# Two-layer mixer with product-key expert lookup for prompt and sample rows

A Trainium2 kernel in raw Bass, and a series of changes to it. Each change is traced through the code, then its result is given.

The kernel keeps residual rows in `X` (slots 1 to 4 for prompt tiles, slot 0 for the samples) and normed rows in `H`. A list of pieces (norms, projections, attention or pooling, key scores) is walked by all engines but Pool in one order, and `psum_jobs` fixes the bank and use number of each PSUM job. Each layer has 33 tasks: 16 experts per row for each of 4 tiles and 8 heads, then one sample task of 8 steps. For a task, Pool gathers `peer_u` and `peer_v` rows, the vector engine searches the keys and takes the products, the scalar engine computes the gates' exponentials and Gelus and the diagonals, and the tensor engine accumulates in banks 6 and 7 (layer 1's sample task: banks 0 and 1). Counting semaphores such as `u_freed`, `v_freed`, `bank_full` and `bank_emptied` order the engines.

## The inputs

The reference program's inputs, by name, type and shape:

~~~text
x_prompt: float32 [1, 512, 1024]
x_sample: float32 [8, 1, 1024]
state_conv: float32 [1, 8, 2, 512]
state_win_k: float32 [1, 8, 1024, 8, 64]
state_win_v: float32 [1, 8, 1024, 8, 64]
state_pool: float32 [1, 8, 15, 1024]
norm_mix: float32 [2, 1024]
w_in_ab: float32 [1, 1024, 3072]
conv_w: float32 [1, 3, 512]
w_out_ab: float32 [1, 1024, 1024]
pool_w: float32 [1, 4, 256, 256]
pool_b: float32 [1, 4, 256]
pool_scale: float32 [1, 1024]
norm_ffn: float32 [2, 1024]
peer_wq: float32 [2, 1024, 2048]
peer_subkeys: float32 [2, 8, 2, 128, 128]
peer_u: float32 [2, 16384, 1024]
peer_v: float32 [2, 16384, 1024]
norm_final: float32 [1024]
~~~

## The kernel

This version passes the check below. Parts that the changes do not touch are left out, as marked.

~~~python
import concourse.bass as bass
from concourse import mybir
from concourse.alu_op_type import AluOpType as ALU
from contextlib import ExitStack
import math
f32 = mybir.dt.float32
u32 = mybir.dt.uint32
i32 = mybir.dt.int32
ACT = mybir.ActivationFunctionType
AX = mybir.AxisListType
P = 128
D = 1024
KD = D // P
SEQ = 512
T = SEQ // P
B = 8
L = 2
NH = 8
HD = 64
DA = NH * HD
CA = DA // P
PAST = 1024
PH = 8
HC = 2 * PH
NK = 128
NE = NK * NK
TOP = 16
EPS = 1e-6
NEG = -1e30
LOWEST = -3.0e38
POOL_W = (2, 4, 8, 16)
NG = len(POOL_W)
GW = D // NG
PS = max(POOL_W) - 1
WC = P
NW = 3
BT = T // 2
BN = BT * P
HT_N = BN + B
NB = 5
ACC_BANK = 6
ROW_BANK = 4
U_SLOTS = 5
V_SLOTS = 8
DIAGS = 4
SETS = 4
PAIRS = TOP // 2
LOW = PH * B
SAMPLE_ROWS = 65
LOC = (P, P, SAMPLE_ROWS)
TASKS = T * PH + 1
NORMS = ((1, 2, 0), (1, 2, 0), (3, 4), (3, 4), (1, 2), (1, 2), (3, 4, 0), (3, 4, 0), (1,), (2,), (3,), (4,), (0,))
FINAL = 8
def has_sample(l, b):
    return (l, b) in ((0, 0), (1, 1))
def pieces(l, b):
    out = []
    e = 4 * l + 2 * b
    def norm(e):
        out.extend([(("squares", e), 2), (("normed", e), 2)])
# ... lines 61 to 67 left out
    if (l, b) == (0, 0):
# ... lines 69 to 77 left out
        out.append((("own",), 1))
        for kind in ("attend", -1), ("exp", 0), ("count", 0):
            out.append(((kind[0], b, kind[1]), 1))
        gated = [("p", b, kind, c) for kind in "cxb" for c in range(CA)]
        for m in range(BT * NH + 1):
            out.append((("attend", b, m), 0.9))
            out.append((("exp", b, m + 1), 0.9))
            if m < 8:
                out.append((gated[m], 2.8))
            elif 8 < m < 13:
                out.append((gated[m - 1], 2.8))
            out.append((("count", b, m + 1), 0.9))
            if m < 8:
                out.append((("qrep", m), 1))
            elif m == 8:
                out.append((("tails", b), 1))
                out.append((("weights",), 1))
            else:
                out.append((("so", m - 9), 1))
        out.append((("gathered",), 1))
        for c in range(KD):
            out.append((("wo", b, c), 2.8))
        for half in range(2):
            for j in range(BT):
                out.append((("wt", b, j, half), 1))
            if b == 0:
                out.append((("wt", b, "s", half), 1))
    elif l == 0:
        transposed(e)
        for kind in "qk":
# ... lines 108 to 154 left out
EARLY = 4
def opening():
    todo = pieces(0, 0)
    n = [piece for piece, _ in todo].index(("sc", 0, 0, EARLY - 1)) + 1
    return [piece for piece, _ in todo[:n]], todo[n:]
AHEAD = TOP // 2
HALF = TOP // 2
def searched_at(task):
    return (task - 1) * TOP - AHEAD
# ... lines 164 to 184 left out
AGENDA = agenda()
# ... lines 186 to 192 left out
CLOSING = closing()
def is_sample(tau):
    return tau % TASKS == T * PH
def steps(tau):
    return PAIRS if is_sample(tau) else TOP
def first(tau):
    return tau * TOP - tau // TASKS * (TOP - PAIRS)
def places(tau, k):
    n = TOP // steps(tau)
    return range(k * n, (k + 1) * n)
def jobs_of(piece):
    kind = piece[0]
    if kind in ("hT", "p", "v", "kn", "wo", "wt", "skT", "pp", "pps", "pl", "q", "sc"):
        return [piece]
    if kind == "small":
        return [("conv_state",), ("conv_w",)]
    if kind == "own":
        return [("kns",), ("qns",)]
    if kind == "tails":
        return [("us",)] if piece[1] == 0 else [("utail",)]
    if kind == "attend":
        b, m = piece[1:]
        out = []
        if m + 1 < BT * NH:
            out.append(("s", b, m + 1))
        if 0 <= m < BT * NH:
            out.append(("pT", b, m))
        if m >= 1 and (m - 1) % NH == NH - 1:
            out.append(("yT", b, (m - 1) // NH))
        return out
    if kind in ("qrep", "so"):
        return [piece]
    if kind == "weights":
        return [("ssT",), ("spT",)]
    return []
def all_pieces():
    return [piece for l in range(L) for b in range(2) for piece, _ in pieces(l, b)]
def chunk_list():
    return [piece for piece in all_pieces() if piece[0] in ("p", "v", "wo", "q")]
def psum_jobs():
    names = [job for piece in all_pieces() for job in jobs_of(piece)]
    cut = names.index(("hT", 3, 0, 0))
    uses, jobs = [0] * NB, {}
    at = -1
    for i, name in enumerate(names):
        at = (at + 1) % (NB if i < cut else NB - 1)
        jobs[name] = (at, uses[at])
        uses[at] += 1
    return jobs
def build(nc, x_prompt, x_sample, state_conv, state_win_k, state_win_v, state_pool, norm_mix, w_in_ab,
          conv_w, w_out_ab, pool_w, pool_b, pool_scale, norm_ffn, peer_wq, peer_subkeys, peer_u, peer_v,
          norm_final, y_prompt, y_sample, conv_prompt, conv_sample, win_k_prompt, win_k_sample,
          win_v_prompt, win_v_sample, pool_prompt, pool_sample):
    JOBS = psum_jobs()
    ctx = ExitStack()
    with ctx:
        def sb(name, shape, dt=f32):
            return ctx.enter_context(nc.sbuf_tensor(name, shape, dt))
        def sem(name):
            return ctx.enter_context(nc.semaphore(name))
        X = sb("X", [P, T + 1, D])
        H = sb("H", [P, (T + 1) * D])
        Hv = H[:, :].rearrange("p (s d) -> p s d", d=D)
        HT = sb("HT", [P, KD, HT_N])
        SC = sb("SC", [P, T * HC * NK + 2 * NK])
        RING = sb("RING", [P, (U_SLOTS + V_SLOTS) * D])
        WCH = sb("WCH", [P, NW, KD, WC])
        KT = sb("KT", [P, CA, SEQ])
        VN = sb("VN", [P, T, DA])
        YT = sb("YT", [P, KD, HT_N])
        SKT = sb("SKT", [P, HC, NK])
        G = sb("G", [P, D])
        hrep = sb("hrep", [P, D])
        ident = sb("ident", [P, P])
        COUNT = sb("COUNT", [P, T, P])
        MASKED = sb("MASKED", [P, T, P])
        POOL_CUR = sb("POOL_CUR", [P, NG, P])
        POOL_PREV = sb("POOL_PREV", [P, NG, P])
        POOL_FIRST = sb("POOL_FIRST", [P, NG, P])
        POOL_STATE_M = sb("POOL_STATE_M", [P, NG, B])
        POOL_NEW_M = sb("POOL_NEW_M", [P, NG, B])
# ... lines 274 to 288 left out
        W = sb("W", [P, 4 * 2 * NK])
# ... lines 290 to 311 left out
        KV = 3 * DA
# ... lines 313 to 327 left out
        UW = BN + 2
# ... lines 329 to 333 left out
        Y = SC[:, o:o + 2 * DA].rearrange("p (a n) -> p a n", a=2)
        S = H[:, 3 * D:4 * D].rearrange("p (a n) -> p a n", a=2)
        PT = H[:, 4 * D:5 * D].rearrange("p (a n) -> p a n", a=2)
# ... lines 337 to 355 left out
        POOL_STEPS = 8 + 5 * NG
# ... lines 357 to 359 left out
        SP_ = SC[:, o:o + 2 * P + SAMPLE_ROWS]
        o += 2 * P + SAMPLE_ROWS
        SPT = SC[:, o:o + 3 * B * NH].rearrange("p (t n) -> p t n", t=3)
        assert o + 3 * B * NH <= T * HC * NK
        CHUNKS = chunk_list()
        PSUM = ctx.enter_context(nc.psum_tensor("PSUM", [P, 8, 512], f32))
# ... lines 366 to 402 left out
        sexp_ready = sem("sexp_ready")
        u_landed = [sem(f"u_landed{s}") for s in range(U_SLOTS)]
        v_landed = [sem(f"v_landed{s}") for s in range(V_SLOTS)]
        prev_saved = sem("prev_saved")
        u_freed = sem("u_freed")
        v_freed = sem("v_freed")
        idx_ready = sem("idx_ready")
        cs_ready = sem("cs_ready")
        gates_exp = sem("gates_exp")
        gelu_done = sem("gelu_done")
        gate_ready = sem("gate_ready")
        diag_ready = sem("diag_ready")
        acc_added = sem("acc_added")
        def bank(name):
            return PSUM[:, JOBS[name][0], :]
        def wait_full(eng, name):
            b, use = JOBS[name]
            eng.wait_ge(bank_full[b], use + 1)
        def emptied(ins, name):
            ins.then_inc(bank_emptied[JOBS[name][0]], 1)
        def wait_emptied(eng, name):
            b, use = JOBS[name]
            eng.wait_ge(bank_emptied[b], use + 1)
        def task(l, i, h):
            return l * TASKS + i * PH + h
        def sample_task(l):
            return l * TASKS + T * PH
        def unit(l, n):
            return l * (T + 1) + n
        def rows_by(e, n=None):
            return sum(len(slots) for slots in NORMS[:e]) + (len(NORMS[e]) if n is None else n)
# ... lines 434 to 439 left out
        def _(sp):
            stores = [0]
            def store(out, src):
                stores[0] += 16
                sp.dma_start(out, src).then_inc(stored, 16)
# ... lines 445 to 454 left out
                sp.dma_start(WCH[:, n % NW, :, :], src).then_inc(w_loaded[n % NW], 16)
            def load_norm(e):
                if e:
                    sp.wait_ge(rows_normed, rows_by(e - 1))
                src = norm_final.unsqueeze(0) if e == FINAL else (norm_ffn if e % 2 else norm_mix)[e // 4:e // 4 + 1, :]
                sp.dma_start(G[:], src.to_broadcast([P, D])).then_inc(g_loaded, 16)
            def load_own(n):
                sp.dma_start(kv[64:65, n % 2, 2, :], (k_s if n < B else v_s)[n % B:n % B + 1, :]).then_inc(kv_loaded[n % 2], 16)
            def load_kv(n):
                b, a = n % B, n % 2
                cache = state_win_k if n < B else state_win_v
                if n >= 2:
                    if n - 2 < B:
                        sp.wait_ge(k_scored, n - 1)
                    else:
                        wait_full(sp, ("so", n - 2 - B))
                sp.dma_start(kv[:, a, 0, :], cache[0, b, PAST - P:PAST, :]).then_inc(kv_loaded[a], 16)
                sp.dma_start(kv[:, a, 1, :], cache[0, b, PAST - 4 * P:PAST, :].rearrange("(r s) n -> r s n", s=4)[:, 0, :]).then_inc(kv_loaded[a], 16)
                sp.dma_start(kv[0:64, a, 2, :], cache[0, b, :, :].rearrange("(r s) n -> r s n", s=16)[:, 0, :]).then_inc(kv_loaded[a], 16)
                if n >= 2:
                    load_own(n)
            def front(piece):
                kind = piece[0]
                if piece in CHUNKS and CHUNKS.index(piece) + NW < len(CHUNKS):
                    wait_full(sp, piece)
                    load_chunk(CHUNKS.index(piece) + NW)
                if kind == "normed":
                    load_norm(piece[1] + 1)
                if kind == "v" and piece[2] == CA - 1:
                    for c in range(CA):
                        wait_emptied(sp, ("v", piece[1], c))
                    for t in range(BT * piece[1], BT * piece[1] + BT):
                        store(win_v_prompt[0, t * P:(t + 1) * P, :], VN[:, t, :])
                if kind == "kn":
                    t = piece[1] * BT + piece[2]
                    wait_emptied(sp, piece)
                    sp.dma_start(win_k_prompt[0, t * P:(t + 1) * P, :], Y[:, t % 2, :]).then_inc(kstage_stored[t % 2], 16)
                if kind == "own":
                    wait_emptied(sp, ("kns",))
                    for c in range(CA):
                        wait_emptied(sp, ("v", 0, c))
                    load_own(0)
                    load_own(1)
                if kind == "qrep":
                    load_kv(piece[1] + 2)
                if kind == "so" and piece[1] + 2 < B:
                    load_kv(B + piece[1] + 2)
                if piece == ("tails", 0):
                    wait_emptied(sp, ("us",))
                    for out, src in ((win_k_sample[0, :, PAST - 1, :], k_s), (win_v_sample[0, :, PAST - 1, :], v_s),
                                     (conv_sample[0, :, 1, :], unew)):
                        sp.dma_start(out, src[0:B, :]).then_inc(own_stored, 16)
                if piece == ("tails", 1):
                    wait_emptied(sp, ("utail",))
                    sp.dma_start(conv_prompt[0, 0, :, :], utail[0:2, :]).then_inc(tail_stored, 16)
                if kind == "sc" and has_sample(*piece[1:3]) and piece[3] % 2 == 1:
                    h = piece[3] // 2
                    wait_emptied(sp, piece)
                    for at in (0, LOW):
                        sp.dma_start(sc64[at + h * B:at + (h + 1) * B, :], sc_s[0:B, h % 2, :, :].rearrange("p c k -> p (c k)")).then_inc(sample_moved[h % 2], 16)
                if kind == "scored" and has_sample(*piece[1:3]):
                    for h in range(2 * PH):
                        sp.dma_start(hrep[h * B:(h + 1) * B, :], Hv[0:B, 0, :]).then_inc(hrep_moved, 16)
                if piece == ("squares", 4):
                    wait_emptied(sp, ("yT", 1, BT - 1))
                    wait_full(sp, ("q", 0, 1, HC - 1))
                    sp.wait_ge(stored, stores[0])
                    sp.dma_start(sk_nat1, peer_subkeys[1]).then_inc(sk_loaded, 16)
                    sp.dma_start(poolw, pool_w[0]).then_inc(pool_loaded, 16)
                    sp.dma_start(pscale, pool_scale[0:1, :].to_broadcast([P, D])).then_inc(pool_loaded, 16)
                    sp.dma_start(pbias, pool_b.rearrange("o g n -> o (g n)").to_broadcast([P, D])).then_inc(pool_loaded, 16)
                if piece == ("squares", 6):
                    wait_full(sp, ("q", 1, 0, HC - 1))
                    sp.dma_start(pstate[0:B * PS, :], state_pool[0].rearrange("b j n -> (b j) n")).then_inc(state_loaded, 16)
                if piece == ("normed", 6):
                    sp.dma_start(pool_prompt[0, 0, :, :], Hv[P - PS:P, T, :]).then_inc(pool_stored, 16)
                    sp.dma_start(pool_sample[0, :, PS - 1, :], Hv[0:B, 0, :]).then_inc(pool_stored, 16)
            for t in range(BT):
                sp.dma_start(X[:, t + 1, :], x_prompt[0, t * P:(t + 1) * P, :]).then_inc(x_loaded, 16)
            sp.wait_ge(consts, 1)
            sp.dma_start(X[0:B, 0, :], x_sample.rearrange("b s d -> (b s) d")).then_inc(x_loaded, 16)
            load_norm(0)
            for n in range(NW):
                load_chunk(n)
            sp.dma_start(conv_rows, conv_w[0].rearrange("i (c p) -> (i c) p", p=P)).then_inc(small_loaded, 16)
            sp.dma_start(conv_st_rows, state_conv[0].rearrange("b j n -> (b j) n")).then_inc(small_loaded, 16)
            sp.dma_start(sk_nat0, peer_subkeys[0]).then_inc(sk_loaded, 16)
            sp.wait_ge(kv_cleared, 1)
            load_kv(0)
            load_kv(1)
            for t in range(BT, T):
                sp.dma_start(X[:, t + 1, :], x_prompt[0, t * P:(t + 1) * P, :]).then_inc(x2_loaded, 16)
            store(conv_sample[0, :, 0, :], state_conv[0, :, 1, :])
            store(pool_sample[0, :, 0:PS - 1, :], state_pool[0, :, 1:PS, :])
            for piece in all_pieces():
                front(piece)
# ... lines 551 to 563 left out
        def _(pool):
            made = [0]
            def step(ins):
                made[0] += 1
                ins.then_inc(pool_consts, 1)
                pool.wait_ge(pool_consts, made[0])
            def keep(ap, base, cm, pattern, fill=0.0, op=ALU.is_ge):
                step(nc.gpsimd.affine_select(out=ap, in_=ap, compare_op=op, fill=fill, base=base,
                                             pattern=pattern, channel_multiplier=cm))
# ... lines 573 to 593 left out
            for src, out in ((state_win_k, win_k_sample), (state_win_v, win_v_sample)):
                for b in range(B):
                    wait_full(pool, pace[n])
                    if n >= 2:
                        pool.wait_ge(cache_copied[n % 2], 16 * (n // 2))
                    pool.dma_start(out[0, b, 0:PAST - 1, :].rearrange("r n -> (r n)").rearrange("(a n) -> a n", a=P),
                                   src[0, b, 1:PAST, :].rearrange("r n -> (r n)").rearrange("(a n) -> a n", a=P)
                                   ).then_inc(cache_copied[n % 2], 16)
                    n += 1
            def gather(rows, slots, table, landed, tau, k):
                use = first(tau) + k
                at = pidx[:, k:k + 1] if is_sample(tau) else idx[:, tau % SETS, k:k + 1]
                pool.indirect_dma_start(
                    rows[:, use % slots, :], None, table.rearrange("l e d -> (l e) d"),
                    bass.IndirectOffsetOnAxis(ap=at, axis=0),
                ).then_inc(landed[use % slots], 16)
            def gather_u(tau, k):
                pool.wait_ge(u_freed, first(tau) + k + 1)
                gather(u_rows, U_SLOTS, peer_u, u_landed, tau, k)
            def gather_v(tau, k):
                if k % 2 == 0:
                    pool.wait_ge(v_freed, first(tau) + k + 2)
                gather(v_rows, V_SLOTS, peer_v, v_landed, tau, k)
            pool.wait_ge(idx_ready, 1)
            for k in range(TOP):
                gather_u(0, k)
            for tau in range(L * TASKS):
                follows = tau + 1 < L * TASKS
                if follows:
                    pool.wait_ge(idx_ready, tau + 2)
                for place in range(TOP):
                    if follows and place in [places(tau + 1, k)[0] for k in range(steps(tau + 1))]:
# ... lines 626 to 629 left out
        def _(pe):
            opened = []
            def open_bank(name):
# ... lines 633 to 635 left out
                if use:
                    pe.wait_ge(bank_emptied[b], use)
                return PSUM[:, b, :]
            def close_bank(ins, name):
                ins.then_inc(bank_full[JOBS[name][0]], 1)
            def transposes(name, width, pieces):
# ... lines 642 to 645 left out
                close_bank(last, name)
            def chunks(row, n=4):
                return [row[:, c * P:(c + 1) * P] for c in range(n)]
            def wait_rows(l, b, e):
                for j in range(BT):
                    for half in range(2):
                        wait_emptied(pe, ("hT", e, j, half))
                if has_sample(l, b):
                    wait_emptied(pe, ("hT", e, "s", 0))
            def across(piece, width, rows=HT):
                w = wait_chunk(pe, piece)
                out = open_bank(piece)
# ... lines 658 to 660 left out
                close_bank(last, piece)
            def along(piece, rows, tiles, sample):
                w = wait_chunk(pe, piece)
                out = open_bank(piece)
# ... lines 665 to 723 left out
            def sample_output(b):
                if b == 0:
                    wait_emptied(pe, ("spT",))
                pe.wait_ge(kv_loaded[b % 2], 64 * (B // 2 + b // 2 + 1))
                out = open_bank(("so", b))
                for c in range(3):
# ... lines 730 to 775 left out
            def front(piece):
# ... lines 777 to 867 left out
                if kind == "sc":
# ... lines 869 to 871 left out
                    for j in range(BT + has_sample(l, b)):
                        m = P if j < BT else B
                        last = nc.tensor.matmul(out[0:m, j * P:(j + 1) * P], qp[:, hc % 2, j * P:j * P + m],
                                                SKT[:, hc, :], start=True, stop=True)
                    close_bank(last, piece)
            def accumulate(k, tau, n, out_n, opens, closes, bank0=ACC_BANK):
                use = first(tau) + k
                pe.wait_ge(v_landed[use % V_SLOTS], 16 * (use // V_SLOTS + 1))
                pe.wait_ge(diag_ready, use + 1)
                for half in range(2):
                    last = nc.tensor.matmul(PSUM[0:out_n, bank0 + half, :], diag[0:n, k % DIAGS, 0:out_n],
                                            v_rows[0:n, use % V_SLOTS, half * 512:(half + 1) * 512],
                                            start=opens and k == 0, stop=closes and k == steps(tau) - 1,
                                            skip_group_check=True)
                last.then_inc(v_freed, 1)
            def tile_unit(l, i):
                if unit(l, i):
                    pe.wait_ge(acc_added, unit(l, i))
                for h in range(PH):
                    for k in range(TOP):
                        accumulate(k, task(l, i, h), P, P, h == 0, h == PH - 1)
                        for piece in AGENDA.get(task(l, i, h) * TOP + k, ()):
                            front(piece)
# ... lines 895 to 916 left out
        def _(act):
            def copy_out(name, out, src, scale=1.0):
                wait_full(act, name)
                emptied(nc.scalar.activation(out, src, ACT.Copy, scale=scale), name)
            def wide(name, n=4, width=P):
                return bank(name)[:, 0:n * width].rearrange("p (c n) -> p c n", c=n)
            def two_tiles(piece, n=P):
                return bank(piece)[:, 0:BT * n].rearrange("p (t n) -> p t n", t=BT)
            def attend(b, m):
                n = BT * NH
                if m >= 1:
                    w = (b * BT + (m - 1) // NH + 1) * P
                    if m >= 3:
                        act.wait_ge(y_done, b * n + m - 2)
                    copy_out(("pT", b, m - 1), PT[:, (m - 1) % 2, 0:w], bank(("pT", b, m - 1))[:, 0:w])
                if (m >= 2 and (m - 2) % NH == NH - 1) or m == n:
                    j = (m - 2) // NH
                    copy_out(("yT", b, j), YT[:, CA:2 * CA, j * P:(j + 1) * P], wide(("yT", b, j)))
            def exponentials(b, m):
                w = (b * BT + m // NH + 1) * P
                act.wait_ge(max_ready, b * BT * NH + m + 1)
                nc.scalar.activation(S[:, m % 2, 0:w], S[:, m % 2, 0:w], ACT.Exp,
                                     bias=negm[:, m % 2:m % 2 + 1]).then_inc(exp_ready, 1)
            def front(piece):
                kind = piece[0]
                if kind == "squares":
                    act.wait_ge(squares_ready, piece[1] + 1)
                    nc.scalar.activation(rstd[:], ss[:], ACT.Sqrt).then_inc(root_ready, 1)
                if kind == "hT":
# ... lines 946 to 952 left out
                if kind == "p" and piece[2] in "cqk":
                    b, k, c = piece[1:]
                    big, small, scale = {"c": (uT[:, c, 2:UW], c_s, 1.0), "q": (qT[:, c, :], qT_s, HD ** -0.5),
                                         "k": (KT[:, c, b * BN:(b + 1) * BN], kT_s, 1.0)}[k]
                    wait_full(act, piece)
                    last = nc.scalar.activation(big, bank(piece)[:, 0:BN], ACT.Copy, scale=scale)
                    if b == 0:
                        last = nc.scalar.activation(small[:, c, :], bank(piece)[:, BN:HT_N], ACT.Copy, scale=scale)
                    emptied(last, piece)
                if kind == "v":
                    b, c = piece[1:]
                    cols = slice(c * P, (c + 1) * P)
                    wait_full(act, piece)
                    last = nc.scalar.activation(VN[:, b * BT:(b + 1) * BT, cols], two_tiles(piece), ACT.Copy)
                    if b == 0:
# ... lines 968 to 986 left out
                if kind == "weights":
                    act.wait_ge(smax_ready, 1)
                    nc.scalar.activation(SP_[0:B * NH, :], bank(("ssT",))[0:B * NH, 0:2 * P + SAMPLE_ROWS], ACT.Exp,
                                         bias=snegm[0:B * NH, 0:1]).then_inc(sexp_ready, 1)
# ... lines 991 to 995 left out
                if kind == "q":
                    l, b, hc = piece[1:]
                    if hc >= 2:
                        wait_full(act, ("sc", l, b, hc - 2))
                    w = HT_N if has_sample(l, b) else BN
                    copy_out(piece, qp[:, hc % 2, 0:w], bank(piece)[:, 0:w])
            def gates(par, tau):
                act.wait_ge(cs_ready, tau + 1)
                nc.scalar.activation(ex[:, par, :], cs[:, par, :], ACT.Exp, bias=ncs[:, par:par + 1],
                                     accum_out=exsum[:, par:par + 1]).then_inc(gates_exp, 1)
            def activate(tau, half):
                n = steps(tau) // 2
                part = slice(half * n, (half + 1) * n)
                act.wait_ge(u_freed, first(tau) + (half + 1) * n + U_SLOTS)
                nc.scalar.activation(act_h[:, tau % SETS, part], dots[:, tau % SETS, part], ACT.Gelu).then_inc(gelu_done, 1)
            def diagonal(tau, k):
                if 2 * k % steps(tau) == 0:
                    act.wait_ge(gate_ready, 2 * tau + 2 * k // steps(tau) + 1)
                selector, n = (sel_b[:], B) if is_sample(tau) else (ident[:], P)
                act.wait_ge(v_freed, first(tau) + k + 1 + V_SLOTS - DIAGS)
                nc.scalar.activation(diag[:, k % DIAGS, 0:n], selector, ACT.Copy,
                                     scale=gate[:, tau % SETS, k:k + 1]).then_inc(diag_ready, 1)
            def between(tau, place):
                if place == 1:
                    activate(tau, 1)
                    if tau + 1 < L * TASKS:
                        gates((tau + 1) % SETS, tau + 1)
                for piece in CLOSING.get((tau, place), ()):
                    front(piece)
                if place == 9 and tau + 1 < L * TASKS:
                    activate(tau + 1, 0)
                if tau or place:
                    for piece in AGENDA.get(tau * TOP + place - 1, ()):
                        front(piece)
# ... lines 1030 to 1043 left out
        def _(dve):
            chain = {"n": 0}
            def step(ins):
                chain["n"] += 1
                ins.then_inc(dve_chain, 1)
                dve.wait_ge(dve_chain, chain["n"])
            V = nc.vector
            def squares(e):
# ... lines 1052 to 1057 left out
                dve.wait_ge(dve_chain, chain["n"])
                V.tensor_scalar(ss[:], ss[:], 1.0 / D, EPS, ALU.mult, ALU.add).then_inc(squares_ready, 1)
            def normed_rows(e):
                dve.wait_ge(root_ready, e + 1)
                step(V.reciprocal(rstd[:], rstd[:]))
                dve.wait_ge(g_loaded, 16 * (min(e, FINAL) + 1))
                for s in NORMS[e]:
                    n = P if s else B
# ... lines 1066 to 1070 left out
            step(V.memset(sc64[:], 0.0))
            V.memset(RING[:, 0:2 * KV], 0.0).then_inc(kv_cleared, 1)
            dve.wait_ge(pool_consts, 8)
            t0 = S[:, 0, :].rearrange("p (a b) -> p a b", a=T)
# ... lines 1075 to 1104 left out
            def sample_placed(l):
                for n in range(2):
                    dve.wait_ge(sample_moved[n], 16 * PH * (l + 1))
            def conv_consts():
                wait_full(dve, ("conv_state",))
# ... lines 1110 to 1164 left out
            def counted(b, m):
# ... lines 1166 to 1169 left out
                V.tensor_tensor_reduce(out=S[:, m % 2, 0:n], in0=S[:, m % 2, 0:n],
                                       in1=COUNT[:, T - 1 - t:T, :].rearrange("p a b -> p (a b)"), scale=1.0, scalar=0.0,
                                       op0=ALU.mult, op1=ALU.add, accum_out=den[:, t % 2, h:h + 1]).then_inc(probs_ready, 1)
            def attention_normed(t):
                dve.wait_ge(probs_ready, (t + 1) * NH)
# ... lines 1175 to 1185 left out
            def sample_scored(b):
                dve.wait_ge(kv_loaded[b % 2], 64 * (b // 2 + 1))
                wait_full(dve, ("qrep", b))
                if b:
# ... lines 1190 to 1193 left out
                V.tensor_reduce(S_all[:, :, b, :], prod.rearrange("p (t h d) -> p t h d", t=3, h=NH), AX.X,
                                ALU.add).then_inc(k_scored, 1)
            def sample_weights():
                R = B * NH
                NS = 2 * P + SAMPLE_ROWS
# ... lines 1199 to 1220 left out
            def sample_gathered():
                dve.wait_ge(sy_done, B)
                V.tensor_copy(YT[:, CA:2 * CA, BN:HT_N],
                              PSUM[:, 6, 0:CA * B].rearrange("p (c b) -> p c b", c=CA)).then_inc(sy_moved, 1)
            def projected(b, j, half):
                piece = ("wt", b, j, half)
# ... lines 1227 to 1244 left out
            def key_scores(l, b, hc):
# ... lines 1246 to 1250 left out
                if has_sample(l, b):
                    if h >= 2 or l:
                        dve.wait_ge(sample_moved[h % 2], 32 * (PH // 2 * l + h // 2))
                    last = V.tensor_copy(sc_s[0:B, h % 2, hc % 2, :], bank(piece)[0:B, BN:BN + NK])
                emptied(last, piece)
            def front(piece):
                kind = piece[0]
                if kind == "squares":
                    if piece[1] == 2:
                        dve.wait_ge(x2_loaded, 16 * BT)
                    if piece[1] == 3:
                        dve.wait_ge(tail_stored, 16)
                    if piece[1] == 7:
                        dve.wait_ge(pool_stored, 32)
                    squares(piece[1])
                if kind == "normed":
                    normed_rows(piece[1])
                    if piece[1] == 0:
                        pool_matrices()
                if kind == "small":
                    conv_consts()
                if kind == "p" and piece[2] == "x":
                    conv_input(piece[1], piece[3])
                if kind == "p" and piece[2] == "b":
                    convolved(piece[1], piece[3])
                if kind == "attend":
                    attend(*piece[1:])
                if kind == "count" and piece[2] < BT * NH:
                    counted(*piece[1:])
                if kind == "qrep":
                    sample_scored(piece[1])
                if kind == "weights":
                    sample_weights()
                if kind == "so":
                    sample_output(piece[1])
                if kind == "gathered":
                    sample_gathered()
                if kind == "wt":
                    projected(*piece[1:])
                if kind == "pl":
                    pool_added(*piece[1:])
                if piece == ("mixed", 0):
                    dve.wait_ge(rows_normed, rows_by(4))
                    V.tensor_copy(prev_rows, Hv[:, BT, :]).then_inc(prev_saved, 1)
                    dve.wait_ge(prev_saved, 1)
                if kind == "sc":
                    key_scores(*piece[1:])
            def search(part, src, st, offset, paired):
                sums = cand.rearrange("p (a b) -> p a b", a=TOP)
                sc = src.rearrange("p (c k) -> p c k", c=2)
                if part == 0:
                    step(V.max(sv[:, 0, 0:8], sc[:, 0, :]))
                if part == 1:
                    step(V.max_index(si[:, 0, 0:8], sv[:, 0, 0:8], sc[:, 0, :]))
                    step(V.match_replace(scw[:, 0, :], sv[:, 0, 0:8], sc[:, 0, :], LOWEST))
                if part == 2:
                    step(V.max(sv[:, 0, 8:16], scw[:, 0, :]))
                    step(V.max_index(si[:, 0, 8:16], sv[:, 0, 8:16], scw[:, 0, :]))
                if part == 3:
                    step(V.max(sv[:, 1, 0:8], sc[:, 1, :]))
                    step(V.max_index(si[:, 1, 0:8], sv[:, 1, 0:8], sc[:, 1, :]))
                if part == 4:
                    step(V.match_replace(scw[:, 1, :], sv[:, 1, 0:8], sc[:, 1, :], LOWEST))
                    step(V.max(sv[:, 1, 8:16], scw[:, 1, :]))
                if part == 5:
                    step(V.max_index(si[:, 1, 8:16], sv[:, 1, 8:16], scw[:, 1, :]))
                    step(V.tensor_tensor(sums, sv[:, 0, :].unsqueeze(2).to_broadcast([P, TOP, TOP]),
                                         sv[:, 1, :].unsqueeze(1).to_broadcast([P, TOP, TOP]), ALU.add))
                if part == 6:
                    step(V.max(cs[:, st, 0:8], cand))
                    step(V.max_index(ci[:, 0:8], cs[:, st, 0:8], cand))
                if part == 7:
                    step(V.match_replace(candw, cs[:, st, 0:8], cand, LOWEST))
                    step(V.max(cs[:, st, 8:16], candw))
                if part == 8:
                    V.tensor_scalar(ncs[:, st:st + 1], cs[:, st, 0:1], -1.0, None, ALU.mult).then_inc(cs_ready, 1)
                    step(V.max_index(ci[:, 8:16], cs[:, st, 8:16], candw))
                if part == 9:
                    step(V.tensor_scalar(cij[:, 0, :], ci[:], 4, None, ALU.logical_shift_right))
                    step(V.tensor_scalar(cij[:, 1, :], ci[:], TOP - 1, None, ALU.bitwise_and))
                    step(V.tensor_copy(cijf[:], cij[:]))
                if part == 10:
                    step(V.tensor_copy(sif[:], si[:]))
                    step(V.tensor_tensor(onehot[:], cijf[:].unsqueeze(3).to_broadcast([P, 2, TOP, TOP]),
                                         iota16[:].unsqueeze(1).unsqueeze(1).to_broadcast([P, 2, TOP, TOP]), ALU.is_equal))
                if part == 11:
                    step(V.tensor_tensor(onehot[:], onehot[:], sif[:].unsqueeze(2).to_broadcast([P, 2, TOP, TOP]), ALU.mult))
                if part == 12:
                    step(V.tensor_reduce(picked[:], onehot[:], AX.X, ALU.add))
                    step(V.tensor_scalar(picked[:, 0, :], picked[:, 0, :], float(NK), float(offset), ALU.mult, ALU.add))
                if part == 13 and paired:
                    V.tensor_tensor(pidx[0:LOW, :], pairs(picked[:, 0, :], True), pairs(picked[:, 1, :], True), ALU.add)
                    V.tensor_tensor(pidx[LOW:P, :], pairs(picked[:, 0, :], False), pairs(picked[:, 1, :], False),
                                    ALU.add).then_inc(idx_ready, 1)
                elif part == 13:
                    V.tensor_tensor(idx[:, st, :], picked[:, 0, :], picked[:, 1, :], ALU.add).then_inc(idx_ready, 1)
            def product(tau, row, k):
                round_, s = divmod(first(tau) + k, U_SLOTS)
                dve.wait_ge(u_landed[s], 16 * (round_ + 1))
                V.tensor_tensor_reduce(out=u_rows[:, s, :], in0=u_rows[:, s, :], in1=row, scale=1.0, scalar=0.0,
                                       op0=ALU.mult, op1=ALU.add,
                                       accum_out=dots[:, tau % SETS, k:k + 1]).then_inc(u_freed, 1)
            def pairs(ap, low):
                return ap.rearrange("p (j two) -> p j two", two=2)[0:LOW, :, 0] if low else \
                    ap.rearrange("p (j two) -> p j two", two=2)[LOW:P, :, 1]
            def weigh(tau, half):
                st, n = tau % SETS, steps(tau) // 2
                part = slice(half * n, (half + 1) * n)
                if half == 0:
                    dve.wait_ge(gates_exp, tau + 1)
                    step(V.reciprocal(rsum[:, tau % 2:tau % 2 + 1], exsum[:, st:st + 1]))
                    if is_sample(tau):
                        V.tensor_copy(pex[0:LOW, :], pairs(ex[:, st, :], True))
                        step(V.tensor_copy(pex[LOW:P, :], pairs(ex[:, st, :], False)))
                weights = pex[:, part] if is_sample(tau) else ex[:, st, part]
                dve.wait_ge(gelu_done, 2 * tau + half + 1)
                V.scalar_tensor_tensor(out=gate[:, st, part], in0=weights, scalar=rsum[:, tau % 2:tau % 2 + 1],
                                       in1=act_h[:, st, part], op0=ALU.mult, op1=ALU.mult).then_inc(gate_ready, 1)
            Xf = X[:, :, :].rearrange("p s d -> p (s d)")
            def add_unit(tau, at, n=P, bank0=ACC_BANK):
                dve.wait_ge(v_freed, V_SLOTS + first(tau))
                for half in range(2):
                    rows = Xf[0:n, at + half * 512:at + half * 512 + 512]
                    last = V.tensor_tensor(rows, PSUM[0:n, bank0 + half, :], rows, ALU.add)
                last.then_inc(acc_added, 1)
            NT = 2 * NK
            def search_step(at):
                n, part = divmod(at, TOP)
                l, place = divmod(n, TASKS)
                if n >= L * TASKS:
                    return
                if part == 0:
                    if place == T * PH:
                        sample_placed(l)
                    elif place % (BT * PH) < PH:
                        h = place % PH
                        wait_emptied(dve, ("sc", l, place // (BT * PH), 2 * h))
                        wait_emptied(dve, ("sc", l, place // (BT * PH), 2 * h + 1))
                search(part, SC[:, place * NT:(place + 1) * NT], n % SETS, l * NE, place == T * PH)
            def between(tau, k):
                if k == 2 and tau:
                    weigh(tau - 1, 1)
                if k == 10:
                    weigh(tau, 0)
                search_step((tau + 1) * TOP + k + AHEAD)
                for piece in AGENDA.get((tau - 1) * TOP + k - 1, ()):
                    front(piece)
                for piece in CLOSING.get((tau - 1, k), ()):
                    front(piece)
            def tile_unit(l, i):
                source = Hv[:, i + 1, :]
                if l or i >= BT:
                    wait_emptied(dve, [name for name in JOBS if JOBS[name][0] == ROW_BANK][-1])
                    dve.wait_ge(u_freed, first(task(l, i, 0)) + U_SLOTS)
                    step(V.tensor_copy(row, source))
                    source = row
                for h in range(PH):
                    tau = task(l, i, h)
                    for k in range(TOP):
                        product(tau, source, k)
                        between(tau, k)
                    if h == 0 and i:
                        add_unit(tau, i * D)
                    elif h == 0 and l:
                        add_unit(tau, 0, B)
            dve.wait_ge(x_loaded, 16 * (BT + 1))
            for piece in opening()[0]:
# ... lines 1418 to 1423 left out
                if piece[0:3] == ("sc", 0, 0) and piece[3] >= 1:
                    for at in range(6 * (piece[3] - 1), 6 * piece[3] if piece[3] + 1 < EARLY else TOP):
                        search_step(at)
            for at in range(TOP, TOP + AHEAD):
                search_step(at)
            for l in range(L):
                for i in range(T):
                    tile_unit(l, i)
                tau = sample_task(l)
                dve.wait_ge(hrep_moved, 32 * PH * (l + 1))
                dve.wait_ge(u_freed, first(tau) + U_SLOTS)
                step(V.tensor_copy(row, hrep[:]))
                for k in range(PAIRS):
                    product(tau, row, k)
                    for place in places(tau, k):
                        between(tau, place)
                if l == L - 1:
                    weigh(tau, 1)
                add_unit(sample_task(l), T * D)
            dve.wait_ge(acc_added, unit(1, T))
# ... lines 1444 to 1449 left out
_INS = ["x_prompt", "x_sample", "state_conv", "state_win_k", "state_win_v", "state_pool", "norm_mix", "w_in_ab",
        "conv_w", "w_out_ab", "pool_w", "pool_b", "pool_scale", "norm_ffn", "peer_wq", "peer_subkeys", "peer_u",
        "peer_v", "norm_final"]
_OUTS = [("y_prompt", (1, SEQ, D)), ("y_sample", (B, 1, D)), ("conv_prompt", (1, 1, 2, DA)),
# ... lines 1454 to 1456 left out
def kernel(**inputs):
# ... lines 1458 to 1462 left out
    for name in _INS:
# ... lines 1464 to 1473 left out
        args.append(nc.dram_tensor(f"in_{name}", a.shape, mybir.dt.from_np(a.dtype), kind="ExternalInput").ap())
    for name, shape in _OUTS:
        args.append(nc.dram_tensor(f"out_{name}", shape, f32, kind="ExternalOutput").ap())
# ... lines 1477 to 1485 left out
~~~

## The check

Each version is built for the chip and then run in the instruction-level simulator with its race detector on. The run must end, and the outputs must be finite and agree with the reference within bounds. A version can fail by a data race (a PSUM bank conflict among them), a semaphore race, a deadlock, NaN or inf, wrong values, a read of memory that it has not written, or a refusal by the build. The simulator fills memory that was never written with NaN and refuses most reads of bytes that still belong to an earlier tile.

## Change 1, to the kernel above

~~~diff
--- before.py
+++ after.py
@@ -1407,7 +1407,7 @@
                 for h in range(PH):
                     tau = task(l, i, h)
                     for k in range(TOP):
-                        product(tau, source, k)
+                        product(tau, Hv[:, i + 1, :], k)
                         between(tau, k)
                     if h == 0 and i:
                         add_unit(tau, i * D)
@@ -1431,10 +1431,8 @@
                     tile_unit(l, i)
                 tau = sample_task(l)
                 dve.wait_ge(hrep_moved, 32 * PH * (l + 1))
-                dve.wait_ge(u_freed, first(tau) + U_SLOTS)
-                step(V.tensor_copy(row, hrep[:]))
                 for k in range(PAIRS):
-                    product(tau, row, k)
+                    product(tau, hrep[:], k)
                     for place in places(tau, k):
                         between(tau, place)
                 if l == L - 1:
~~~

The change makes `product` read `Hv[:, i + 1, :]` for every tile and `hrep` for the sample task, and drops the sample's `u_freed` wait and copy into `row`. Two things are to be checked: whether each `Hv` slot keeps its tile's normed rows until the tile's last `product` has read them, and whether `hrep` holds its layer's rows until the last sample `product` has read them.

`NORMS` gives the feed-forward norms slots 1 and 2 in entries 1 and 5, and slots 3 and 4 in entries 3 and 7. A slot's next norm needs `X` with the tile's expert sum. `add_unit(tau, i * D)` adds tile `i - 1` during the next tile, and `add_unit(sample_task(l), T * D)` adds tile 3; both stand behind that tile's 128 `product` calls on the same engine. `S` and `PT` share slots 3 and 4, but layer 0's attention ends before entry 3 refills them. `add_unit` first waits on `v_freed` for the tile's last row; `accumulate` raises it only after waiting on `diag_ready`, and the scalar engine raises that only after `activate` has waited on `u_freed` for the products, so every read precedes the overwrite.

`hrep` is filled for layer 0 by 16 copies, 16 × 16 = 256 = `32 * PH`, and again at `("scored", 1, 1)` with layer 1's rows. SP first passes `load_norm(7)`, which waits for `rows_by(6)` = 17. `NORMS[6]` includes slot 4, whose layer-0 sum is added after the sample's eight products. Those reads therefore precede the refill. The dropped wait protected only `row`, which no `product` reads now.

Verdict: it passes the check.

Result: the version passed the check.

## Change 2, to the kernel above

~~~diff
--- before.py
+++ after.py
@@ -84,16 +84,15 @@
             out.append((("exp", b, m + 1), 0.9))
             if m < 8:
                 out.append((gated[m], 2.8))
-            elif 8 < m < 13:
-                out.append((gated[m - 1], 2.8))
-            out.append((("count", b, m + 1), 0.9))
-            if m < 8:
                 out.append((("qrep", m), 1))
             elif m == 8:
                 out.append((("tails", b), 1))
                 out.append((("weights",), 1))
             else:
+                if m < 13:
+                    out.append((gated[m - 1], 2.8))
                 out.append((("so", m - 9), 1))
+            out.append((("count", b, m + 1), 0.9))
         out.append((("gathered",), 1))
         for c in range(KD):
             out.append((("wo", b, c), 2.8))
~~~

The change moves each `("count", b, m + 1)` piece in `pieces` behind the `qrep`, `tails`, `weights`, gated and `so` pieces of the same step. Two things are to be checked: whether `psum_jobs` still numbers each bank's uses in the order in which the engines open and empty them, and whether no piece now ahead of `count` waits, through any engine, on that `counted`'s `probs_ready`.

`jobs_of` has no case for `count` and returns an empty list for it. In steps 0 to 7 the other pieces stay in the order `attend`, `exp`, `gated[m]`, `qrep`; in step 8 they stay `tails`, `weights`; in steps 9 to 12 `gated[m - 1]` still precedes `so`, and steps 13 to 16 hold `so` with no gated piece. The list `names` is unchanged name for name, so each bank keeps its numbering and the engines that walk the list keep that order.

Step `m` counts head `m + 1`. The transpose `("pT", b, m + 1)` belongs to the `attend` of step `m + 1`, behind this count in either order. `attention_normed(t)` needs `(t + 1) * NH` counts: heads 0 to 7 are complete after step 6, heads 0 to 15 after step 14. What `counted` needs from the scalar engine is the `exp` piece of its own step, which still stands ahead of `qrep`, `weights` and `so` there. In step 8, `smax_ready` and `sexp_ready` pass between the two engines inside `weights`. No moved piece depends on the later count, so no circle forms.

Verdict: it passes the check.

Result: the version passed the check.

## Change 3, to the kernel above

~~~diff
--- before.py
+++ after.py
@@ -44,6 +44,7 @@
 V_SLOTS = 8
 DIAGS = 4
 SETS = 4
+SHARE = 4
 PAIRS = TOP // 2
 LOW = PH * B
 SAMPLE_ROWS = 65
@@ -197,6 +198,12 @@
     return PAIRS if is_sample(tau) else TOP
 def first(tau):
     return tau * TOP - tau // TASKS * (TOP - PAIRS)
+def by_vector(tau, k):
+    return tau < BT * PH and k % SHARE == SHARE - 1
+def pe_rows(use):
+    return use - min(use, BT * PH * TOP) // SHARE
+def vector_rows(use):
+    return use - pe_rows(use)
 def places(tau, k):
     n = TOP // steps(tau)
     return range(k * n, (k + 1) * n)
@@ -406,6 +413,7 @@
         prev_saved = sem("prev_saved")
         u_freed = sem("u_freed")
         v_freed = sem("v_freed")
+        v_added = sem("v_added")
         idx_ready = sem("idx_ready")
         cs_ready = sem("cs_ready")
         gates_exp = sem("gates_exp")
@@ -611,8 +619,15 @@
                 pool.wait_ge(u_freed, first(tau) + k + 1)
                 gather(u_rows, U_SLOTS, peer_u, u_landed, tau, k)
             def gather_v(tau, k):
-                if k % 2 == 0:
-                    pool.wait_ge(v_freed, first(tau) + k + 2)
+                use = first(tau) + k
+                if use < V_SLOTS:
+                    pool.wait_ge(v_freed, V_SLOTS)
+                elif use - V_SLOTS < BT * PH * TOP:
+                    pool.wait_ge(v_freed, V_SLOTS + pe_rows(use - V_SLOTS + 1))
+                    if k % SHARE == SHARE - 1:
+                        pool.wait_ge(v_added, vector_rows(use - V_SLOTS + 1))
+                elif k % 2 == 0:
+                    pool.wait_ge(v_freed, V_SLOTS + pe_rows(use - V_SLOTS + 2))
                 gather(v_rows, V_SLOTS, peer_v, v_landed, tau, k)
             pool.wait_ge(idx_ready, 1)
             for k in range(TOP):
@@ -876,12 +891,15 @@
                     close_bank(last, piece)
             def accumulate(k, tau, n, out_n, opens, closes, bank0=ACC_BANK):
                 use = first(tau) + k
+                if by_vector(tau, k):
+                    return
+                last_row = max(n for n in range(steps(tau)) if not by_vector(tau, n))
                 pe.wait_ge(v_landed[use % V_SLOTS], 16 * (use // V_SLOTS + 1))
-                pe.wait_ge(diag_ready, use + 1)
+                pe.wait_ge(diag_ready, pe_rows(use) + 1)
                 for half in range(2):
-                    last = nc.tensor.matmul(PSUM[0:out_n, bank0 + half, :], diag[0:n, k % DIAGS, 0:out_n],
+                    last = nc.tensor.matmul(PSUM[0:out_n, bank0 + half, :], diag[0:n, pe_rows(use) % DIAGS, 0:out_n],
                                             v_rows[0:n, use % V_SLOTS, half * 512:(half + 1) * 512],
-                                            start=opens and k == 0, stop=closes and k == steps(tau) - 1,
+                                            start=opens and k == 0, stop=closes and k == last_row,
                                             skip_group_check=True)
                 last.then_inc(v_freed, 1)
             def tile_unit(l, i):
@@ -1012,8 +1030,11 @@
                 if 2 * k % steps(tau) == 0:
                     act.wait_ge(gate_ready, 2 * tau + 2 * k // steps(tau) + 1)
                 selector, n = (sel_b[:], B) if is_sample(tau) else (ident[:], P)
-                act.wait_ge(v_freed, first(tau) + k + 1 + V_SLOTS - DIAGS)
-                nc.scalar.activation(diag[:, k % DIAGS, 0:n], selector, ACT.Copy,
+                if by_vector(tau, k):
+                    return
+                row = pe_rows(first(tau) + k)
+                act.wait_ge(v_freed, row + 1 + V_SLOTS - DIAGS)
+                nc.scalar.activation(diag[:, row % DIAGS, 0:n], selector, ACT.Copy,
                                      scale=gate[:, tau % SETS, k:k + 1]).then_inc(diag_ready, 1)
             def between(tau, place):
                 if place == 1:
@@ -1368,7 +1389,8 @@
                                        in1=act_h[:, st, part], op0=ALU.mult, op1=ALU.mult).then_inc(gate_ready, 1)
             Xf = X[:, :, :].rearrange("p s d -> p (s d)")
             def add_unit(tau, at, n=P, bank0=ACC_BANK):
-                dve.wait_ge(v_freed, V_SLOTS + first(tau))
+                dve.wait_ge(v_freed, V_SLOTS + pe_rows(first(tau)))
+                dve.wait_ge(v_added, vector_rows(first(tau)))
                 for half in range(2):
                     rows = Xf[0:n, at + half * 512:at + half * 512 + 512]
                     last = V.tensor_tensor(rows, PSUM[0:n, bank0 + half, :], rows, ALU.add)
@@ -1387,9 +1409,22 @@
                         wait_emptied(dve, ("sc", l, place // (BT * PH), 2 * h))
                         wait_emptied(dve, ("sc", l, place // (BT * PH), 2 * h + 1))
                 search(part, SC[:, place * NT:(place + 1) * NT], n % SETS, l * NE, place == T * PH)
+            def add_row(tau, k):
+                use = first(tau) + k
+                slot = use % V_SLOTS
+                x = X[:, tau // PH + 1, :]
+                dve.wait_ge(v_landed[slot], 16 * (use // V_SLOTS + 1))
+                dve.wait_ge(gate_ready, 2 * tau + 2 * k // TOP + 1)
+                dve.wait_ge(v_added, vector_rows(use))
+                V.scalar_tensor_tensor(out=x, in0=v_rows[:, slot, :], scalar=gate[:, tau % SETS, k:k + 1], in1=x,
+                                       op0=ALU.mult, op1=ALU.add).then_inc(v_added, 1)
             def between(tau, k):
                 if k == 2 and tau:
                     weigh(tau - 1, 1)
+                if k and tau and by_vector(tau - 1, k - 1):
+                    add_row(tau - 1, k - 1)
+                if k == 0 and tau >= 2 and by_vector(tau - 2, TOP - 1):
+                    add_row(tau - 2, TOP - 1)
                 if k == 10:
                     weigh(tau, 0)
                 search_step((tau + 1) * TOP + k + AHEAD)
~~~

The change has the vector engine add every fourth value row of the first `BT * PH` tasks straight into `X` through `add_row`, counted by a new semaphore `v_added`. Two things are to be checked: whether `gather_v` waits for the last reader of each `v_rows` slot, and whether every `v_added` count awaited in `add_unit` comes from `add_row` calls issued earlier on that engine.

`gather_v` reuses the slot of row `use - V_SLOTS`, eight uses back, and 8 is a multiple of `SHARE`, so `k % SHARE` also tells the kind of reader that the earlier row had. For a tensor-engine row it waits for `V_SLOTS + pe_rows(use - V_SLOTS + 1)`, which counts that row's `accumulate`. At `k % SHARE == SHARE - 1` it also waits for `vector_rows(use - V_SLOTS + 1)` on `v_added`, which counts that row's `add_row`. The slots are guarded.

`add_unit` first runs in `tile_unit(0, 1)`, after all 16 steps of task 8. There `first(8)` = 128, `pe_rows(128)` = 128 − 32 = 96, and `v_added` must reach 32. By then `between` has issued rows 3, 7 and 11 of tasks 0 to 7, which is 24 calls. Row 15 is issued at `k == 0` two tasks later, so tasks 2 to 8 supply it for tasks 0 to 6, seven more: 31.

The missing call is row 15 of task 7, issued in `between(9, 0)`. That stands behind `add_unit` in the same in-order stream. The vector engine waits for its own later instruction and the kernel deadlocks.

Verdict: it deadlocks.

Result: the version deadlocked.

~~~text
DeadlockException: Deadlock detected!
simulate(): machine quiescent with 13 timeline(s) still parked — deadlock:
  Core 0: DVE waits for an instruction of its own.
  Core 0: DVE is stuck at I-20203 (TensorTensor, kernel.py:1396): v_added (Sem167) is 31 and must be >= 32. DVE I-20210 (TensorScalarPtr, kernel.py:1419) would add 1, but comes 5 instructions after this wait, on the same engine; 32 more instructions would add to it.
  Core 0: SP is stuck at I-362 (DMACopy, kernel.py:463): bank_full0 (Sem100) is 39 and must be >= 40. PE I-10661 (Matmult, kernel.py:674) would add 1, but comes 27 instructions after I-10628, where PE is stuck; 37 more instructions would add to it.
  Core 0: PE is st
~~~

## Change 4, on top of change 2

~~~diff
--- before.py
+++ after.py
@@ -457,11 +457,9 @@
                     sp.wait_ge(rows_normed, rows_by(e - 1))
                 src = norm_final.unsqueeze(0) if e == FINAL else (norm_ffn if e % 2 else norm_mix)[e // 4:e // 4 + 1, :]
                 sp.dma_start(G[:], src.to_broadcast([P, D])).then_inc(g_loaded, 16)
-            def load_own(n):
-                sp.dma_start(kv[64:65, n % 2, 2, :], (k_s if n < B else v_s)[n % B:n % B + 1, :]).then_inc(kv_loaded[n % 2], 16)
             def load_kv(n):
                 b, a = n % B, n % 2
-                cache = state_win_k if n < B else state_win_v
+                cache, own = (state_win_k, k_s) if n < B else (state_win_v, v_s)
                 if n >= 2:
                     if n - 2 < B:
                         sp.wait_ge(k_scored, n - 1)
@@ -470,8 +468,7 @@
                 sp.dma_start(kv[:, a, 0, :], cache[0, b, PAST - P:PAST, :]).then_inc(kv_loaded[a], 16)
                 sp.dma_start(kv[:, a, 1, :], cache[0, b, PAST - 4 * P:PAST, :].rearrange("(r s) n -> r s n", s=4)[:, 0, :]).then_inc(kv_loaded[a], 16)
                 sp.dma_start(kv[0:64, a, 2, :], cache[0, b, :, :].rearrange("(r s) n -> r s n", s=16)[:, 0, :]).then_inc(kv_loaded[a], 16)
-                if n >= 2:
-                    load_own(n)
+                sp.dma_start(kv[64:65, a, 2, :], own[b:b + 1, :]).then_inc(kv_loaded[a], 16)
             def front(piece):
                 kind = piece[0]
                 if piece in CHUNKS and CHUNKS.index(piece) + NW < len(CHUNKS):
@@ -492,8 +489,9 @@
                     wait_emptied(sp, ("kns",))
                     for c in range(CA):
                         wait_emptied(sp, ("v", 0, c))
-                    load_own(0)
-                    load_own(1)
+                    sp.wait_ge(kv_cleared, 1)
+                    load_kv(0)
+                    load_kv(1)
                 if kind == "qrep":
                     load_kv(piece[1] + 2)
                 if kind == "so" and piece[1] + 2 < B:
@@ -538,9 +536,6 @@
             sp.dma_start(conv_rows, conv_w[0].rearrange("i (c p) -> (i c) p", p=P)).then_inc(small_loaded, 16)
             sp.dma_start(conv_st_rows, state_conv[0].rearrange("b j n -> (b j) n")).then_inc(small_loaded, 16)
             sp.dma_start(sk_nat0, peer_subkeys[0]).then_inc(sk_loaded, 16)
-            sp.wait_ge(kv_cleared, 1)
-            load_kv(0)
-            load_kv(1)
             for t in range(BT, T):
                 sp.dma_start(X[:, t + 1, :], x_prompt[0, t * P:(t + 1) * P, :]).then_inc(x2_loaded, 16)
             store(conv_sample[0, :, 0, :], state_conv[0, :, 1, :])
@@ -1430,10 +1425,8 @@
                     tile_unit(l, i)
                 tau = sample_task(l)
                 dve.wait_ge(hrep_moved, 32 * PH * (l + 1))
-                dve.wait_ge(u_freed, first(tau) + U_SLOTS)
-                step(V.tensor_copy(row, hrep[:]))
                 for k in range(PAIRS):
-                    product(tau, row, k)
+                    product(tau, hrep[:], k)
                     for place in places(tau, k):
                         between(tau, place)
                 if l == L - 1:
~~~

The change folds `load_own` into `load_kv`, moves the first two `load_kv` calls into the `own` piece, and makes the sample's `product` read `hrep` directly. Two things are to be checked: whether the moved loads follow the clearing of `kv` and still supply every `kv_loaded` count awaited, and whether `hrep` stays unwritten until the layer's last sample `product` has read it.

`V.memset(RING[:, 0:2 * KV], 0.0)` raises `kv_cleared`, and the `own` piece waits for it before `load_kv(0)` and `load_kv(1)`. The same piece has already waited for `("kns",)` and the four `v` jobs, so the rows of `k_s` and `v_s` exist. Each `load_kv` issues four copies, 64 counts. `own` loads n = 0 and 1, `qrep` loads 2 to 9, `so` loads 10 to 15: eight per parity, 512 counts. `sample_scored` asks for `64 * (b // 2 + 1)`, `sample_output` for at most 64 × 8 = 512. `own` precedes the first `qrep` in the list, so no reader waits on a load behind it.

`hrep` is written only for `("scored", 0, 0)` and `("scored", 1, 1)`. Before the second, SP handles `("normed", 6)`, where `load_norm(7)` waits for 17 normed slots. Those include slot 4, whose layer-0 sum enters `X` through `add_unit(sample_task(l), T * D)`, after the eight sample products in the vector engine's order. All eight reads of `hrep` come before the refill.

Verdict: it passes the check.

Result: the version passed the check.

## Change 5, to the kernel above

~~~diff
--- before.py
+++ after.py
@@ -231,14 +231,7 @@
     return [piece for piece in all_pieces() if piece[0] in ("p", "v", "wo", "q")]
 def psum_jobs():
     names = [job for piece in all_pieces() for job in jobs_of(piece)]
-    cut = names.index(("hT", 3, 0, 0))
-    uses, jobs = [0] * NB, {}
-    at = -1
-    for i, name in enumerate(names):
-        at = (at + 1) % (NB if i < cut else NB - 1)
-        jobs[name] = (at, uses[at])
-        uses[at] += 1
-    return jobs
+    return {name: (i % NB, i // NB) for i, name in enumerate(names)}
 def build(nc, x_prompt, x_sample, state_conv, state_win_k, state_win_v, state_pool, norm_mix, w_in_ab,
           conv_w, w_out_ab, pool_w, pool_b, pool_scale, norm_ffn, peer_wq, peer_subkeys, peer_u, peer_v,
           norm_final, y_prompt, y_sample, conv_prompt, conv_sample, win_k_prompt, win_k_sample,
~~~

The change makes `psum_jobs` deal all jobs round-robin over `NB` banks, without the switch to `NB - 1` banks from `("hT", 3, 0, 0)` on. Two things are to be checked: whether the last job in `ROW_BANK` can be emptied before `tile_unit` first waits for it, and whether `bank_full` and `bank_emptied` counts still match each bank's uses in order.

`tile_unit` first enters `if l or i >= BT` for tile 2 of layer 0, task 16, and waits for the last name whose bank is `ROW_BANK`, 4. With `i % NB` over the whole list, that name is among the last five. `all_pieces` ends with layer 1's batch 1, which has 16 `q` and 16 `sc` jobs, so the awaited job belongs to it. That batch starts from `NORMS[6]`, slots 3, 4 and 0. Tile 2's layer-0 sum enters slot 3 in the `add_unit` of tile 3, behind this wait on the same engine.

The other engines cannot help. After 256 products `u_freed` stands at 5 + 256 = 261, and Pool's `gather_u(16, 5)` needs 262. Value gathers behind it are not issued, `accumulate` waits on `v_landed`, the tensor engine fills no further bank, and the scalar engine waits on `bank_full`. `bank_emptied[4]` stays short.

The pair `(i % NB, i // NB)` numbers each bank's uses 0, 1, 2 in list order, so the counts agree. The vector engine waits for work behind itself: a deadlock.

Verdict: it deadlocks.

Result: the version deadlocked.

~~~text
DeadlockException: Deadlock detected!
simulate(): machine quiescent with 5 timeline(s) still parked — deadlock:
  Core 0: DVE waits for ACT, ACT waits for PE, PE waits for PL, PL waits for DVE.
  Core 0: DVE is stuck at I-21006 (EventSemaphore, just before kernel.py:1398): bank_emptied4 (Sem109) is 47 and must be >= 70. ACT I-16488 (Activation, kernel.py:913) would add 1, but comes 1 instruction after I-16487, where ACT is stuck; 22 more instructions would add to it. What other engines have yet to add would bring it only to 60, and what DVE would add comes after this wait.
  Core 0: ACT is stuck at I-16487 (EventSemaphore, just before kernel.py:913): bank_full3 (Sem103) is 47 and must be >= 48. PE I-11412 (Matmult, kernel.py:867) would add 1, but comes 8 instructions after I-11402, where PE is stuck; 22 more instructions would add to it.
[cut]
~~~

## Change 6, on top of change 2

~~~diff
--- before.py
+++ after.py
@@ -44,6 +44,7 @@
 V_SLOTS = 8
 DIAGS = 4
 SETS = 4
+SHARE = 4
 PAIRS = TOP // 2
 LOW = PH * B
 SAMPLE_ROWS = 65
@@ -196,6 +197,12 @@
     return PAIRS if is_sample(tau) else TOP
 def first(tau):
     return tau * TOP - tau // TASKS * (TOP - PAIRS)
+def by_vector(tau, k):
+    return tau < BT * PH and k % SHARE == SHARE - 1
+def pe_rows(use):
+    return use - min(use, BT * PH * TOP) // SHARE
+def vector_rows(use):
+    return use - pe_rows(use)
 def places(tau, k):
     n = TOP // steps(tau)
     return range(k * n, (k + 1) * n)
@@ -405,6 +412,7 @@
         prev_saved = sem("prev_saved")
         u_freed = sem("u_freed")
         v_freed = sem("v_freed")
+        v_added = sem("v_added")
         idx_ready = sem("idx_ready")
         cs_ready = sem("cs_ready")
         gates_exp = sem("gates_exp")
@@ -610,8 +618,15 @@
                 pool.wait_ge(u_freed, first(tau) + k + 1)
                 gather(u_rows, U_SLOTS, peer_u, u_landed, tau, k)
             def gather_v(tau, k):
-                if k % 2 == 0:
-                    pool.wait_ge(v_freed, first(tau) + k + 2)
+                use = first(tau) + k
+                if use < V_SLOTS:
+                    pool.wait_ge(v_freed, V_SLOTS)
+                elif use - V_SLOTS < BT * PH * TOP:
+                    pool.wait_ge(v_freed, V_SLOTS + pe_rows(use - V_SLOTS + 1))
+                    if k % SHARE == SHARE - 1:
+                        pool.wait_ge(v_added, vector_rows(use - V_SLOTS + 1))
+                elif k % 2 == 0:
+                    pool.wait_ge(v_freed, V_SLOTS + pe_rows(use - V_SLOTS + 2))
                 gather(v_rows, V_SLOTS, peer_v, v_landed, tau, k)
             pool.wait_ge(idx_ready, 1)
             for k in range(TOP):
@@ -875,12 +890,15 @@
                     close_bank(last, piece)
             def accumulate(k, tau, n, out_n, opens, closes, bank0=ACC_BANK):
                 use = first(tau) + k
+                if by_vector(tau, k):
+                    return
+                last_row = max(n for n in range(steps(tau)) if not by_vector(tau, n))
                 pe.wait_ge(v_landed[use % V_SLOTS], 16 * (use // V_SLOTS + 1))
-                pe.wait_ge(diag_ready, use + 1)
+                pe.wait_ge(diag_ready, pe_rows(use) + 1)
                 for half in range(2):
-                    last = nc.tensor.matmul(PSUM[0:out_n, bank0 + half, :], diag[0:n, k % DIAGS, 0:out_n],
+                    last = nc.tensor.matmul(PSUM[0:out_n, bank0 + half, :], diag[0:n, pe_rows(use) % DIAGS, 0:out_n],
                                             v_rows[0:n, use % V_SLOTS, half * 512:(half + 1) * 512],
-                                            start=opens and k == 0, stop=closes and k == steps(tau) - 1,
+                                            start=opens and k == 0, stop=closes and k == last_row,
                                             skip_group_check=True)
                 last.then_inc(v_freed, 1)
             def tile_unit(l, i):
@@ -1011,8 +1029,11 @@
                 if 2 * k % steps(tau) == 0:
                     act.wait_ge(gate_ready, 2 * tau + 2 * k // steps(tau) + 1)
                 selector, n = (sel_b[:], B) if is_sample(tau) else (ident[:], P)
-                act.wait_ge(v_freed, first(tau) + k + 1 + V_SLOTS - DIAGS)
-                nc.scalar.activation(diag[:, k % DIAGS, 0:n], selector, ACT.Copy,
+                if by_vector(tau, k):
+                    return
+                row = pe_rows(first(tau) + k)
+                act.wait_ge(v_freed, row + 1 + V_SLOTS - DIAGS)
+                nc.scalar.activation(diag[:, row % DIAGS, 0:n], selector, ACT.Copy,
                                      scale=gate[:, tau % SETS, k:k + 1]).then_inc(diag_ready, 1)
             def between(tau, place):
                 if place == 1:
@@ -1367,7 +1388,8 @@
                                        in1=act_h[:, st, part], op0=ALU.mult, op1=ALU.mult).then_inc(gate_ready, 1)
             Xf = X[:, :, :].rearrange("p s d -> p (s d)")
             def add_unit(tau, at, n=P, bank0=ACC_BANK):
-                dve.wait_ge(v_freed, V_SLOTS + first(tau))
+                dve.wait_ge(v_freed, V_SLOTS + pe_rows(first(tau)))
+                dve.wait_ge(v_added, vector_rows(first(tau)))
                 for half in range(2):
                     rows = Xf[0:n, at + half * 512:at + half * 512 + 512]
                     last = V.tensor_tensor(rows, PSUM[0:n, bank0 + half, :], rows, ALU.add)
@@ -1386,9 +1408,22 @@
                         wait_emptied(dve, ("sc", l, place // (BT * PH), 2 * h))
                         wait_emptied(dve, ("sc", l, place // (BT * PH), 2 * h + 1))
                 search(part, SC[:, place * NT:(place + 1) * NT], n % SETS, l * NE, place == T * PH)
+            def add_row(tau, k):
+                use = first(tau) + k
+                slot = use % V_SLOTS
+                x = X[:, tau // PH + 1, :]
+                dve.wait_ge(v_landed[slot], 16 * (use // V_SLOTS + 1))
+                dve.wait_ge(gate_ready, 2 * tau + 2 * k // TOP + 1)
+                dve.wait_ge(v_added, vector_rows(use))
+                V.scalar_tensor_tensor(out=x, in0=v_rows[:, slot, :], scalar=gate[:, tau % SETS, k:k + 1], in1=x,
+                                       op0=ALU.mult, op1=ALU.add).then_inc(v_added, 1)
             def between(tau, k):
                 if k == 2 and tau:
                     weigh(tau - 1, 1)
+                if k and tau and by_vector(tau - 1, k - 1):
+                    add_row(tau - 1, k - 1)
+                if k == TOP - 1 and tau and by_vector(tau - 1, k):
+                    add_row(tau - 1, k)
                 if k == 10:
                     weigh(tau, 0)
                 search_step((tau + 1) * TOP + k + AHEAD)
~~~

The change has the vector engine add every fourth value row of the first `BT * PH` tasks into `X` through `add_row`, a task's last row at step `TOP - 1` of the next task. Two things are to be checked: whether every `v_added` count awaited in `add_unit` is reached by earlier `add_row` calls, and whether `gather_v` waits for the last reader of each `v_rows` slot.

`add_unit` waits for `vector_rows(first(tau))` and follows every `between` call of its task. At task 8, `first(8)` = 128 gives 128 − 96 = 32. `between` issues rows 3, 7 and 11 of a task at steps 4, 8 and 12 of the next task and row 15 at step 15, so after step 15 of task 8 all four rows of tasks 0 to 7 are issued: 32. At task 16 the need is 64 and tasks 0 to 15 have given 64; it stays 64 afterwards. Inside `add_row`, `vector_rows(use)` rises in the order of issue. Rows 11 and 15 need the second `gate_ready` of their task, raised by `weigh` at step 2.

`gather_v` reuses the slot of row `use - 8`. For a tensor-engine row, `pe_rows(use - V_SLOTS + 1)` counts that row's `accumulate`; at `k % SHARE == SHARE - 1`, `vector_rows(use - V_SLOTS + 1)` counts its `add_row`. From use 264 on, the earlier readers are all tensor-engine rows, and each even `k` waits for two of them. Every slot is refilled after its last reader. The gather behind an `add_row`'s `v_landed` wait needs, of the vector rows, those up to eight uses back, which this engine added earlier.

Verdict: it passes the check.

Result: the version passed the check.
